# RMS-normalised 2-D neighbourhood attention layer with gating, output projection and residual

A Trainium2 kernel in Tile, and a series of changes to it. Each change is traced through the code, then its result is given.

The kernel projects a 2048 by 1024 input to queries, keys, values and gates, with operands split into a high and a low float32r half and with a seven-product block scheme in two stages. Projected tiles go to DRAM buffers such as `qd`, `kd` and `vd`, and `must` issues a pending store before the code loads the same data back. Attention then runs over 32 cycles of one head pair and one 512-token block each, and the generators `values_left` and `outputs` supply matmuls that `feed` issues between its steps. The output stage adds the residual, normalises each row and multiplies by the gain held in `late["nf"]`. Tile derives the semaphores from tile accesses and grants a slot at each tile's first write, while the Python code sets the order of issue.

## The inputs

The reference program's inputs, by name, type and shape:

~~~text
x: float32 [1, 2048, 1024]
norm_0: float32 [1024]
w_in_0: float32 [1024, 4096]
rpb_0: float32 [16, 15, 31]
w_out_0: float32 [1024, 1024]
norm_1: float32 [1024]
w_in_1: float32 [1024, 10240]
w_out_1: float32 [1024, 1024]
norm_f: float32 [1024]
~~~

## The kernel

This version passes the check below. Parts that the changes do not touch are left out, as marked.

~~~python
from contextlib import ExitStack
import numpy as np
import concourse.bass as bass
import concourse.tile as tile
from concourse import mybir
from concourse._compat import with_exitstack
from concourse.masks import make_identity
F32 = mybir.dt.float32
F32R = mybir.dt.float32r
BF16 = mybir.dt.bfloat16
I32 = mybir.dt.int32
AF = mybir.ActivationFunctionType
OP = mybir.AluOpType
PSUM = bass.MemoryType.PSUM
DRAM = bass.MemoryType.DRAM
S, D, H, HD = 2048, 1024, 16, 64
ROWS, GW, KH, KW = 32, 64, 8, 16
NK = D // 128
NU = 4 * D // 256
NP = H // 2
EPS = 1e-6
ROOT = (0.703952253, 2.38924456)
ROOT_K = 2 * (2 * ROOT[0]) ** 2
NF_SCALE = -2 * ROOT[0] * 0.375 * ROOT_K ** 2
NEG = -1e30
RES_BUFS, RES_EARLY = 3, 1
KEY_ROWS = [(0, 11), (4, 19), (12, 27), (20, 32)]
ROW_TYPE = [0, 1, 1, 2]
COL_TYPE = [0, 1, 1, 2]
TYPE_N = [(KEY_ROWS[t][1] - KEY_ROWS[t][0]) * 24 for t in (0, 1, 3)]
TAB_AT = [6 * sum(TYPE_N[:t]) for t in range(4)]
EDGE = 8
KINDS = {"q": 0, "k": 4, "v": 8, "g": 12}
def bias_tables(rpb):
    out = []
    for t in range(3):
        T = (0, 1, 3)[t]
# ... lines 38 to 51 left out
def build(ctx, tc, x, xr, xt, wg, tab, w_out, n0, nf, out):
    nc = tc.nc
    ctx.enter_context(tc.manual_schedule())
    dram = ctx.enter_context(tc.tile_pool(name="dram", bufs=1, space=DRAM))
    qd = [dram.tile([128, S], F32, name=f"qd{p}") for p in range(NP)]
    kd = [dram.tile([128, S], F32, name=f"kd{p}") for p in range(NP)]
    sgd = [dram.tile([128, S], F32, name=f"sgd{p}") for p in range(NP)]
    vd = [dram.tile([4, S, 128], F32, name=f"vd{u}") for u in range(2)]
    ogd = [dram.tile([128, 4, NP, 128], F32, name=f"ogd{T}") for T in range(4)]
    def pool(name, bufs):
        p = ctx.enter_context(tc.tile_pool(name=name, bufs=bufs))
        return lambda shape, dt, nm: p.tile(shape, dt, name=nm, tag=name)
    one = ctx.enter_context(tc.tile_pool(name="one", bufs=1))
# ... lines 65 to 71 left out
    def vh(shape, dt, nm):
        if not vhalf:
            t = vp([128, 1024], dt, nm)
            vhalf.extend((t[:, :512], t[:, 512:]))
        return vhalf.pop(0)
# ... lines 77 to 82 left out
    def sixths():
        t = pt([128, 3072], F32R, "sixths")
        return [t[:, i * 512:i * 512 + 512] for i in range(6)]
# ... lines 86 to 88 left out
    tiny = ctx.enter_context(tc.tile_pool(name="tiny", bufs=6))
    banks = ctx.enter_context(tc.tile_pool(name="banks", bufs=8, space=PSUM))
    def bank(n, name):
        return banks.tile([128, n], F32, name=name, tag="bank")
# ... lines 93 to 97 left out
    ident = one.tile([128, 128], F32, name="ident")
    make_identity(nc, ident)
    ones = one.tile([128, 128], F32, name="ones")
    nc.vector.memset(ones, 1.0)
    onesr = one.tile([128, 128], F32R, name="onesr")
    rt = one.tile([128, 16], F32, name="rt")
    rth = one.tile([128, 8], F32, name="rth")
    g0 = one.tile([128, NK], F32, name="g0")
    accs = [one.tile([128, 512], F32, name=f"acc{i}") for i in range(2)]
    nc.scalar.dma_start(g0, n0)
    def rsqrt(y, m, n):
        h = tiny.tile([128, 8], I32, name="h")[:, :n]
        a = tiny.tile([128, 8], F32, name="a")[:, :n]
        nc.vector.tensor_scalar(h, m.bitcast(I32), 1, None, op0=OP.arith_shift_right)
        nc.vector.tensor_scalar(y.bitcast(I32), h, -1, 0x5F3759DF, op0=OP.mult, op1=OP.add)
        for _ in range(3):
            nc.vector.tensor_tensor(a, y, y, OP.mult)
            nc.vector.scalar_tensor_tensor(a, a, -0.5, m, op0=OP.mult, op1=OP.mult)
            nc.vector.scalar_tensor_tensor(y, a, 1.5, y, op0=OP.add, op1=OP.mult)
    hh, hl = {}, {}
    rb = {}
    raws, wh, wl, asked_at = {}, {}, {}, {}
    woh, wol = {}, {}
    def load_item(it):
        kind, a, b = it
        t = raws[it] = raw([128, 512], F32, "raw")
        asked_at[it] = now()
        if kind == "x":
            nc.sync.dma_start(t, xt[a * 128:(a + 1) * 128, b * 512:(b + 1) * 512])
        elif kind == "w":
            nc.sync.dma_start(t, wg[a[0], :, 512 * b:512 * b + 512])
        else:
            nc.sync.dma_start(t, w_out[a * 128:(a + 1) * 128, b * 512:(b + 1) * 512])
    def use_item(it):
        kind, a, b = it
        state["event"] = clock[0]
        t = raws.pop(it)
        if kind == "x":
            normed("x%d1" % (a // 4 + 1), b, a % 4, t)
            split_to(hh[a, b], hl[a, b], t, None)
        elif kind == "w":
            t = t.rearrange("p (k c) -> p k c", c=256)
            if a[0] == WV[0]:
                wh[b], wl[b] = wp([128, 2, 512], F32R, "wh"), wp([128, 2, 512], F32R, "wl")
            o = (a[0] - WV[0]) * 256
            split_to(wh[b][:, :, o:o + 256], wl[b][:, :, o:o + 256], t, None)
        else:
            h, l = xs([128, 512], F32R, "woh"), xs([128, 512], F32R, "wol")
            woh[a, b], wol[a, b] = h, l
            nc.scalar.activation(h, t, AF.Copy)
            nc.vector.tensor_tensor(l, t, h.bitcast(F32), OP.subtract)
    rows = {}
    def square(t, half, tile_):
        c = t // 4
        if c not in rows:
            rows[c] = tiny.tile([128, 8], F32, name="ss")
        i = 2 * (t % 4) + half
        nc.scalar.activation(tile_, tile_, AF.Square, accum_out=rows[c][:, i:i + 1])
    def stats(c):
        ss = rows.pop(c)
        m = tiny.tile([128, 8], F32, name="m")[:, :4]
        nc.vector.tensor_tensor(m, ss[:, 0:8:2], ss[:, 1:8:2], OP.add)
        nc.vector.tensor_scalar(m, m, 1.0 / D, EPS, op0=OP.mult, op1=OP.add)
        rsqrt(rt[:, 4 * c:4 * c + 4], m, 4)
        if c < 2:
            nc.vector.tensor_scalar(rth[:, 4 * c:4 * c + 4], rt[:, 4 * c:4 * c + 4], 0.5, None, op0=OP.mult)
    dgs = {}
    def diagonal(c):
        dg = ev([128, 512], F32, "dg")
        for i in range(4):
            nc.vector.tensor_scalar(dg[:, i * 128:(i + 1) * 128], ident, rt[:, 4 * c + i:4 * c + i + 1], None,
                                    op0=OP.mult)
        dgs[c] = h, l = ev([128, 512], F32R, "dgh"), ev([128, 512], F32R, "dgl")
        nc.scalar.activation(h, dg, AF.Copy)
        nc.vector.tensor_tensor(l, dg, h.bitcast(F32), OP.subtract)
    def spread_rstd(c):
        p = bank(512, "prb")
        h, l = dgs.pop(c)
        nc.tensor.matmul(p, onesr, h, start=True, stop=False)
        nc.tensor.matmul(p, onesr, l, start=False, stop=True)
        rb[c] = rbp([128, 512], F32, "rb")
        if c < 2:
            nc.scalar.activation(lay("k", rb[c]), of("k", p), AF.Copy)
        else:
            nc.scalar.activation(rb[c], p, AF.Copy)
    def reorder_rstd(c):
        t = rbp([128, 512], F32, "rb")
        nc.scalar.activation(t.rearrange("p (s r c) -> p s r c", r=8, c=8),
                             rb[c].rearrange("p (r s c) -> p s r c", s=8, c=8), AF.Copy)
        rb[c] = t
    units_two = [(k, j) for j in range(4) for k in "kqg"]
    attending = [False]
    WV = KINDS["v"] + 2, 1
    items = [("w", (WV[0] + a, 1), b) for b in range(4) for a in range(2)]
    items += [("x", b, 3) for b in range(4)] + [("o", a, b) for b in range(2) for a in range(NK)]
    AHEAD = 5
    clock = [0.0]
    runs = [0]
    def now():
        return clock[0] + 26 * runs[0]
    state = dict(used=0, loaded=0, done=8, event=0.0)
    def may_use(it):
        return it[0] != "o" or state["done"] >= 12 + 4 * it[2]
    def load_ahead():
        while state["loaded"] < min(len(items), state["used"] + AHEAD):
            load_item(items[state["loaded"]])
            state["loaded"] += 1
    def consume(n, asked=False, turn=False):
        for _ in range(n):
            load_ahead()
            if attending[0] and not asked and not turn:
                return
            if state["used"] == len(items) or not may_use(items[state["used"]]):
                return
            if attending[0] and now() - asked_at[items[state["used"]]] < 36 and not asked:
                return
            it = items[state["used"]]
            state["used"] += 1
            use_item(it)
    def need(it):
        while it in items[state["used"]:]:
            before = state["used"]
            consume(1, True)
            assert state["used"] > before, (it, items[state["used"]])
    def of(kind, t):
        return t.rearrange("p (r c s) -> p r s c", c=8, s=8) if kind == "k" else t.rearrange("p (n s) -> p s n", s=8)
    def lay(kind, t):
        return t.rearrange("p (r s c) -> p r s c", s=8, c=8) if kind == "k" else t.rearrange("p (s n) -> p s n", s=8)
    later = []
    def store(key, lag, f):
        n = len(later)
        while n and later[n - 1][0] > clock[0] + lag:
            n -= 1
        later.insert(n, (clock[0] + lag, key, f))
    def due(n):
        clock[0] += n
        while later and later[0][0] <= clock[0]:
            later.pop(0)[2]()
    written = set()
    def must(*keys):
        assert all(k in written for k in keys), keys
        for n in range(len(later) - 1, -1, -1):
            if later[n][1] in keys:
                for _ in range(n + 1):
                    later.pop(0)[2]()
                break
    def evac(kind, hp, c, p, then):
        tmp = ev([128, 512], F32, "tmp")
        nc.vector.tensor_tensor(lay(kind, tmp), of(kind, p), lay(kind, rb[c]), OP.mult)
        then.append(lambda: give(kind, hp, c, tmp))
# ... lines 248 to 263 left out
    def evac_v(u, t, p):
        v = ev([128, 512], F32, "v")
        nc.scalar.activation(v, p, AF.Copy, scale=rth[:, t:t + 1] if t < 8 else 0.5)
        dst = vd[u].rearrange("h n d -> n h d")[t * 128:t * 128 + 128]
        written.add(("v", u, t))
        store(("v", u, t), 8, lambda: nc.sync.dma_start(dst, v.rearrange("p (h d) -> p h d", h=4)))
# ... lines 270 to 273 left out
    def seven_products(us, c0, X1, also):
        seq = [(n, P) for n in range(len(us)) for P in order7]
        last = len(us) - 1
        A, F, B, U = {}, {}, {}, {}
        made = [0]
        def load_w(n, f):
            A[n, f] = raw([128, 512], F32, "raw")
            k, j = us[n]
            b = 512 * quarter[f]
            nc.sync.dma_start(A[n, f], wg[KINDS[k] + j, :, b:b + 512])
        def form(n, P):
            src = A[n, uses[P][0]]
            F[n, P] = t = wp([128, 2, 512], F32R, "f")
            split_to(t[:, 0], t[:, 1], src, HD ** -0.5 if us[n][0] == "q" else None)
        def sum_(n, f):
            a, b, o = {"S1": ("A21", "A22", OP.add), "S2": ("S1", "A11", OP.subtract),
                       "S3": ("A11", "A21", OP.subtract), "S4": ("A12", "S2", OP.subtract)}[f]
            A[n, f] = xp([128, 512], F32, "s") if f in ("S1", "S2") else A[n, {"S3": "A21", "S4": "A12"}[f]]
            nc.vector.tensor_tensor(A[n, f], A[n, a], A[n, b], o)
# ... lines 293 to 305 left out
        def keep(n):
            kind = us[n][0]
            U[n, 1] = ep([128, 512], F32, "p1")
            nc.scalar.activation(lay(kind, U[n, 1]), of(kind, B[n, 1]), AF.Copy)
        def add(n, i, P):
            kind = us[n][0]
            U[n, i] = xp([128, 512], F32, "u")
            nc.vector.tensor_tensor(lay(kind, U[n, i]), of(kind, B[n, P]), lay(kind, U[n, 1]), OP.add)
        def out_(n, a, c, P, u, then):
            kind, j = us[n]
            tmp = ev([128, 512], F32, "tmp")
            nc.vector.tensor_tensor(lay(kind, tmp), of(kind, B[n, P]), lay(kind, u), OP.add)
            if c0 == 0:
                nc.gpsimd.tensor_tensor(tmp, tmp, rb[c], OP.mult)
            then.append(lambda: give(kind, 2 * j + a, c, tmp))
        def ahead(i, lead=6):
            n, j = divmod(i, 7)
            if j == 5 and n + 2 <= last:
                for f in ("A21", "A22", "A11"):
                    load_w(n + 2, f)
            if j == 0 and n + 1 <= last:
                load_w(n + 1, "A12")
            while made[0] < len(seq) and made[0] <= i + lead:
                form(*seq[made[0]])
                made[0] += 1
            f = {0: "S1", 1: "S2", 2: "S3", 4: "S4"}.get(j)
            if f and n + 1 <= last:
                sum_(n + 1, f)
        def run():
            then = []
            for i, (n, P) in enumerate(seq):
                product(n, P)
                kind, j = us[n]
                now, then = then, []
                if P == 1:
                    keep(n)
                elif P == 6:
                    add(n, "2", 6)
                elif P == 2:
                    if c0 == 0:
                        evac(kind, 2 * j, c0, B[n, 2], then)
                    else:
                        then.append(lambda kind=kind, j=j, p=B[n, 2]: give(kind, 2 * j, c0, p, True))
                elif P == 7:
                    add(n, "3", 7)
                elif P == 5:
                    out_(n, 1, c0 + 1, 5, U[n, "3"], then)
                elif P == 4:
                    out_(n, 1, c0, 4, U[n, 1], then)
                elif P == 3:
                    out_(n, 0, c0 + 1, 3, U[n, "2"], then)
                for f in now:
                    f()
                ahead(i)
                also(n - last, i - 7 * n)
            for f in then:
                f()
        return ahead, run
    def gain(f, k):
        r = 4 * (int(f[1]) - 1) + k
        return g0[:, r:r + 1]
    def load_x(c0, f, k, to, cols=slice(0, 512)):
        r, c = int(f[1]) - 1, int(f[2]) - 1 + c0
        nc.sync.dma_start(to[:, cols], xt[(4 * r + k) * 128:(4 * r + k + 1) * 128, c * 512 + cols.start:c * 512 + cols.stop])
    def normed(f, c, k, t):
        nc.vector.scalar_tensor_tensor(t, t, gain(f, k), rb[c], op0=OP.mult, op1=OP.mult)
    def split_to(h, l, t, scale):
        if scale is None:
            nc.scalar.activation(h, t, AF.Copy)
            nc.vector.tensor_tensor(l, t, h.bitcast(F32), OP.subtract)
        else:
            nc.scalar.activation(h, t, AF.Copy, scale=scale)
            nc.vector.scalar_tensor_tensor(l, t, scale, h.bitcast(F32), op0=OP.mult, op1=OP.subtract)
    VR, W = {}, {}
    def load_v0(u, a, b, t=None, cols=slice(0, 512), by=nc.sync):
        key = u, a, b
        if key not in VR:
            VR[key] = t or raw([128, 512], F32, "raw")
        o = 512 * b
        by.dma_start(VR[key][:, cols], wg[KINDS["v"] + 2 * u + a, :, o + cols.start:o + cols.stop])
# ... lines 386 to 400 left out
    def values_of(X1, u, ts, ks):
        for t in ts:
            if ks[0] == 0:
                ps[t] = bank(512, "pv")
        for k in ks:
            x = X1["B%d%d" % (k // 4 + 1, ts[0] // 4 % 2 + 1)][k % 4]
            h, l = W[u, k // 2][0][:, k % 2], W[u, k // 2][1][:, k % 2]
            for m, (a, b) in enumerate(((x[0], h), (x[0], l), (x[1], h))):
                for t in ts:
                    o = slice(t % 4 * 128, t % 4 * 128 + 128)
                    nc.tensor.matmul(ps[t], a[:, o], b, start=k == 0 and m == 0, stop=k == NK - 1 and m == 2)
                    due(1)
    def fours(p, n, dt):
        t = p([128, n * 512], dt, "four")
        return [t[:, i * 512:i * 512 + 512] for i in range(n)]
    def places_of(slots):
        for a in slots:
            yield from fours(*a, F32R) if isinstance(a, tuple) else [a]
# ... lines 419 to 421 left out
    def stage_one():
# ... lines 423 to 433 left out
        def load(f, k):
            load_x(0, f, k, land[f][k])
        def split(f, t, k, scale=None):
            if f == "T1":
                X1.setdefault(f, []).append((xs([128, 512], F32R, "h"), xs([128, 512], F32R, "l")))
            elif f[0] == "T":
                X1.setdefault(f, []).append((next(slots), next(slots)))
            split_to(*X1[f][k], t, scale and gain(scale, k))
        rows_in = {}
        def load_rows(*hs):
            for t, j in hs:
                rows_in[t, j] = row_at.pop(0)
                nc.sync.dma_start(rows_in[t, j], xr[t * 128:t * 128 + 128, 512 * j:512 * j + 512])
        def square_rows(*hs):
            for t, j in hs:
                row_at.append(rows_in.pop((t, j)))
                square(t, j, row_at[-1])
# ... lines 451 to 597 left out
        def tile_v(t, *do):
            values_of(X1, 1, (t,), range(NK))
            for f in do:
                f()
        def t4():
            for k in range(4):
                d = land["x21"][k]
                nc.vector.scalar_tensor_tensor(d, d, gain("x21", k), land["x11"][k], op0=OP.mult, op1=OP.subtract)
        def some(f, x, *ks):
            return lambda: [split(f, land[x][k], k) for k in ks]
        def slot(*is_):
            return lambda: [ahead(i, -1) for i in is_]
        def t1(*ks):
            return lambda: [split("T1", land["x12"][k], k, "x11") for k in ks]
        v = lambda t: lambda: evac_v(1, t, ps[t])
        tile_v(4, some("T2", "x11", 0, 1, 2, 3))
        tile_v(5, v(4), t4, slot(-9), some("T3", "x22", 0, 1))
        tile_v(6, v(5), some("T3", "x22", 2, 3), slot(-8, -7))
        tile_v(7, v(6), lambda: diagonal(0), some("T4", "x21", 0), slot(-6))
        tile_v(0, v(7), lambda: spread_rstd(0), some("T4", "x21", 1), lambda: diagonal(1))
        tile_v(1, v(0), lambda: spread_rstd(1), t1(0, 1, 2))
        tile_v(2, v(1), t1(3), some("T4", "x21", 2, 3))
        values_of(X1, 1, (3,), (0, 1))
        v(2)()
        ahead(-5)
        values_of(X1, 1, (3,), (2, 3))
        ahead(-4)
        ahead(-3)
        values_of(X1, 1, (3,), (4, 5))
        ahead(-2)
        values_of(X1, 1, (3,), (6, 7))
        ahead(-1)
        v(3)()
        run()
    def stage_two():
        x12, x11, x21 = L2["x12"], L2["x11"], L2["x21"]
        x22 = [xp([128, 512], F32, "land") for _ in range(4)]
        sixth = sixths()
        for k in range(4):
            load_x(2, "x22", k, x22[k])
        slots = {"T2": places_of([(emp, 4)] + [(kp, 2)] * 2),
                 "T3": places_of([(sp, 1)] * 2 + sixth),
                 "T4": places_of([(vh, 1)] * 4 + [(emp, 4)])}
        def also(n, i):
            if then:
                then.pop(0)()
            if n == 0:
                if i == 0:
                    load_ahead()
                if i in (1, 2, 3, 4):
                    consume(1)
                if i == 5:
                    consume(2)
                if i == 3:
                    for f in (load_tab(0, 0), load_k(0, 0), load_q(0, 0)):
                        f()
        ahead, run = seven_products(units_two, 2, X2, also)
        def pair(u, ts, *do):
            for b in range(4):
                values_of(X2, u, ts, (2 * b, 2 * b + 1))
                if b < len(do):
                    do[b]()
        def both(*fs):
            return lambda: [f() for f in fs]
        def block(f, x, *ks):
            def g():
                if f not in X2:
                    X2[f] = [(xs([128, 512], F32R, "h"), xs([128, 512], F32R, "l")) for _ in range(4)]
                for k in ks:
                    normed(f, 3, k, x[k])
                    split_to(*X2[f][k], x[k], None)
            return g
        def w(u, b):
            return lambda: [split_v(u, a, b) for a in range(2)]
        def lw(u, *bs):
            return lambda: [load_v0(u, a, b) for b in bs for a in range(2)]
        def v(u, *ts):
            return lambda: [evac_v(u, t, ps[t]) for t in ts]
        def t123(*ks):
            def g():
                for k in ks:
                    a, b, c = x11[k], x12[k], x22[k]
                    e = nc.gpsimd if k == 3 else nc.vector
                    e.tensor_tensor(c, c, b, OP.subtract)
                    e.tensor_tensor(b, b, a, OP.subtract)
                    e.tensor_tensor(a, a, c, OP.add)
            return g
        def t4(*ks):
            def g():
                for k in ks:
                    nc.gpsimd.tensor_tensor(x21[k], x21[k], x11[k], OP.subtract)
            return g
        def form(f, x, *ks):
            def g():
                for k in ks:
                    h, l = next(slots[f]), next(slots[f])
                    X2.setdefault(f, []).append((h, l))
                    split_to(h, l, x[k], None)
            return g
        def t1(*ks):
            def g():
                for k in ks:
                    split_to(*X2["B12"][k], x12[k], None)
                X2["T1"] = X2["B12"]
            return g
        pair(0, (8, 9), both(w(0, 3), lambda: spread_rstd(3)), block("B12", x12, 0, 1), block("B12", x12, 2, 3),
             block("B22", x22, 0, 1))
        pair(0, (12, 13), both(v(0, 8, 9), block("B22", x22, 2, 3)), both(t123(0), t123(3)), t123(1), t123(2))
        pair(0, (14, 15), v(0, 12, 13), form("T3", x22, 0, 1), both(form("T3", x22, 2, 3), lambda: ahead(-9, -1)),
             form("T2", x11, 0, 1))
        pair(0, (10, 11), both(v(0, 14, 15), form("T2", x11, 2, 3), lambda: ahead(-8, -1)), both(lambda: ahead(-7, -1), t1(0, 1)),
             both(lambda: ahead(-6, -1), lambda: ahead(-5)), both(lambda: ahead(-4), lambda: ahead(-3), lambda: ahead(-2)))
        ahead(-1)
        then = [both(v(0, 10, 11), t1(2, 3)), both(t4(0, 1, 2, 3), form("T4", x21, 0)), form("T4", x21, 1, 2), form("T4", x21, 3)]
        for k in range(4):
            hh[k, 2], hl[k, 2] = X2["B11"][k]
            hh[k, 3], hl[k, 3] = X2["B12"][k]
            hh[4 + k, 2], hl[4 + k, 2] = X2["B21"][k]
            hh[4 + k, 3], hl[4 + k, 3] = X2["B22"][k]
        run()
    def values_left():
        for t in range(8, 16):
            c, o = t // 4, slice(t % 4 * 128, t % 4 * 128 + 128)
            p = bank(512, "pv")
            if t == 13:
                late_loads()
                for k in range(RES_EARLY):
                    load_res(*turns_[k])
            for k in range(NK):
                if t == 15 and k in (2, 4) and og_ready(k // 2 - 1):
                    more_og()
                for a in range(2):
                    need(("w", (WV[0] + a, 1), k // 2))
                need(("x", k, c))
                h, l = wh[k // 2][:, k % 2], wl[k // 2][:, k % 2]
                for m, (x_, w_) in enumerate(((hh[k, c], h), (hh[k, c], l), (hl[k, c], h))):
                    nc.tensor.matmul(p, x_[:, o], w_, start=k == 0 and m == 0, stop=k == NK - 1 and m == 2)
                    yield 1
            state["event"] = clock[0]
            evac_v(1, t, p)
            state["done"] = t + 1
    KT, VT, QT, EM, SG = {}, {}, {}, {}, {}
    LAST, stored_at = {}, {}
    order = [(p, T) for T in range(4) for p in range(NP)]
    pairs = [(p, T, (h, h + 1)) for p, T in order for h in (0, 2)]
    N = len(pairs)
    lastp = {T: p for p, T in order}
    def slot(T, p):
        return 7 if p == lastp[T] else p - (p > lastp[T])
    def load_k(p, T):
        r0, r1 = KEY_ROWS[T]
        must(*[("k", p, c) for c in range(r0 // 8, (r1 + 7) // 8)])
        def keys():
            KT[p, T] = t = kp([128, 1024], F32, "kt")
            n0, n1 = max(r0 * GW - EDGE, 0), min(r1 * GW + EDGE, S)
            a = EDGE - (r0 * GW - n0)
            if r0 == 0:
                nc.gpsimd.memset(t[:, :a], 0.0)
            if r1 == ROWS:
                nc.gpsimd.memset(t[:, a + n1 - n0:a + n1 - n0 + EDGE], 0.0)
            nc.sync.dma_start(t[:, a:a + n1 - n0], kd[p][:, n0:n1])
        return keys
    def load_q(p, T):
        must(("q", p, T))
        def queries():
            QT[p, T] = t = qp([128, 512], F32, "qt")
            nc.sync.dma_start(t, qd[p][:, T * 512:T * 512 + 512])
        return queries
    def load_v(p, T):
        r0, r1 = KEY_ROWS[T]
        must(*[("v", p // 4, t) for t in range(r0 // 2, (r1 + 1) // 2)])
        rows = vd[p // 4][p % 4].rearrange("(k s) d -> k s d", s=8)[8 * r0:8 * r1]
        VT[p, T] = t = vp([128, 1024], F32, "vt").rearrange("p (s d) -> p s d", s=8)
        nc.sync.dma_start(t[:8 * (r1 - r0)], rows)
    def load_sg(p, T):
        must(("g", p, T))
        SG[p, T] = sp([128, 512], F32, "sgt")
        nc.sync.dma_start(SG[p, T], sgd[p][:, T * 512:T * 512 + 512])
    def load_tab(p, T):
        ty = ROW_TYPE[T]
        def table():
            n = TYPE_N[ty]
            t = emp([128, 2160], F32, "em")[:, :6 * n]
            for c in range(6):
                EM[p, T, c // 2, c % 2] = t[:, c * n:c * n + n]
            nc.sync.dma_start(t, tab[p, :, TAB_AT[ty]:TAB_AT[ty] + 6 * n])
        return table
    X, PT, O, ST = {}, {}, {}, {}
    def scores(i, between=None):
# ... lines 787 to 801 left out
        ST[i] = st = tiny.tile([128, 12], F32, name="st")
# ... lines 803 to 814 left out
    def normalise(i):
        st = ST.pop(i)
        nc.vector.reciprocal(st[:, 8:12], st[:, 4:8])
        for j, C in enumerate(pairs[i][2]):
            for s in range(2):
                o = 8 + 2 * j + s
                nc.gpsimd.tensor_scalar(X[i, C][s], X[i, C][s], st[:, o:o + 1], 1.0, op0=OP.mult, op1=OP.mult)
    def turns(m):
# ... lines 823 to 826 left out
        for j in range(3):
# ... lines 828 to 836 left out
            for h in range(2):
                c = slice(cs[h][0], cs[h][-1] + 1)
                (nc.vector.tensor_copy if h else lambda o, i_: nc.scalar.activation(o, i_, AF.Copy))(
                    to[:k, :, 2 - j, c, h], at[h][:k, :, c])
    def values(m):
        p, T = order[m]
        k = 8 * (KEY_ROWS[T][1] - KEY_ROWS[T][0])
        o = bank(512, "o")
        vt = VT.pop((p, T))
        t = PT.pop(m).rearrange("p (s b q) -> p s b q", s=2, q=64)
        for C in range(4):
            X.pop((2 * m + C // 2, C))
        for strip in range(8):
            g0, g1 = max(strip - 1, 0), min(strip + 1, 7)
            b = 9 * g0 + 8 * (1 - strip)
            for s in range(2):
                nc.tensor.matmul(o[s * 64:s * 64 + 64, g0 * 64:g1 * 64 + 64].rearrange("d (g q) -> d g q", q=64),
                                 vt[:k, strip, s * 64:s * 64 + 64], t[:k, s, b:b + 9 * (g1 - g0) + 1:9],
                                 start=strip == 0, stop=strip == 7, skip_group_check=True)
        og = ev([128, 512], F32, "og")
        nc.vector.tensor_tensor(og, o, SG.pop((p, T)), OP.mult)
        def keep():
            nc.sync.dma_start(ogd[T][:, :, slot(T, p)], og.rearrange("p (i q) -> p i q", i=4))
            written.add(("og", p, T))
            stored_at[p, T] = clock[0]
        def direct():
            t = lp([128, 512], F32R, "last")
            LAST[T] = h, l = t[:, :256], t[:, 256:]
            nc.scalar.activation(h, og[:, :256], AF.Copy)
            nc.vector.tensor_tensor(l, og[:, :256], h.bitcast(F32), OP.subtract)
        if T == 3 and p == lastp[T]:
            store(("last", T), 2, direct)
        store(("og", p, T), 4, keep)
    late = {}
    def late_loads():
        for j in range(2):
            nc.sync.dma_start(accs[j], bass.AP(tensor=nf.tensor, offset=nf.offset + 512 * j,
                                               ap=[[0, 128], [1, 512]]))
            store(("nf", j), 40, lambda j=j: nc.scalar.activation(accs[j], accs[j], AF.Copy, scale=float(D) ** 0.5 * NF_SCALE))
        late["nf"] = accs
    RES, G, Y = {}, {}, {}
    tiles = S // 128
    def parts(n):
        T, i = divmod(n, 4)
        return NK - 1 if T == 3 and i < 2 else NK
    def og_ready(n):
        T = n // 4
        return all(("og", p, T) in written and clock[0] - stored_at[p, T] >= 12 for p in range(NP)
                   if slot(T, p) < parts(n))
    def whole(n):
        return parts(n) == NK or n // 4 in LAST
    def load_og(n):
        T, i = divmod(n, 4)
        must(*[("og", p, T) for p in range(NP) if slot(T, p) < parts(n)])
        G[n] = t = wp([128, NK, 128], F32, "ograw")
        nc.sync.dma_start(t[:, :parts(n)], ogd[T][:, i, :parts(n)])
    def load_res(n, j):
        RES[n, j] = rbp([128, 512], F32, "xr")
        nc.sync.dma_start(RES[n, j], x[n * 128:n * 128 + 128, 512 * j:512 * j + 512])
    def split_og(n):
        t = G[n]
        state["event"] = clock[0]
        h, l = wp([128, NK, 128], F32R, "gh"), wp([128, NK, 128], F32R, "gl")
        for j in range(2):
            s = slice(4 * j, min(4 * j + 4, parts(n)))
            nc.scalar.activation(h[:, s], t[:, s], AF.Copy)
            nc.vector.tensor_tensor(l[:, s], t[:, s], h[:, s].bitcast(F32), OP.subtract)
        G[n] = [(h[:, i], l[:, i]) for i in range(parts(n))]
        if parts(n) < NK:
            q = slice(n % 4 * 128, n % 4 * 128 + 128)
            G[n].append((LAST[n // 4][0][:, q], LAST[n // 4][1][:, q]))
    squared = [0]
    def add_rows(n, j, ps):
        xr = RES.pop((n, j))
        state["event"] = clock[0]
        if j == 0:
            Y[n] = [], tiny.tile([128, 8], F32, name="st3")
        y, st = (raw if j else ev)([128, 512], F32, "y"), Y[n][1]
        Y[n][0].append(y)
        if n == tiles - 1:
            cut = [slice(0, 256), slice(256, 512)] if j else [slice(0, 512)]
            for s in cut:
                nc.vector.tensor_tensor(y[:, s], ps[:, s], xr[:, s], OP.add)
            for k, s in enumerate(cut):
                to = st[:, (j if k == 0 else 5):(j if k == 0 else 5) + 1]
                nc.scalar.activation(xr[:, s], y[:, s], AF.Square, scale=0.5 ** 0.5, accum_out=to)
            if j == 0:
                nc.vector.tensor_scalar(st[:, 6:7], st[:, 0:1], 0.5 * D * EPS, None, op0=OP.add)
                nc.scalar.activation(st[:, 7:8], st[:, 6:7], AF.Sqrt)
            else:
                nc.vector.tensor_scalar(st[:, 7:8], st[:, 1:2], st[:, 6:7], None, op0=OP.add)
            w = (raw if j else ev)([128, 512], F32, "yw")
            nc.vector.scalar_tensor_tensor(w, y, 0.5 ** 0.5 / NF_SCALE, late["nf"][j], op0=OP.mult, op1=OP.mult)
            Y[n][0][j] = w
            squared[0] += 1
            return
        nc.vector.tensor_tensor(y, ps, xr, OP.add)
        def square():
            nc.scalar.activation(xr, y, AF.Square, scale=0.5 ** 0.5, accum_out=st[:, j:j + 1])
            squared[0] += 1
        store(("y", n, j), 5, square)
    def finish(n):
        y, st = Y[n]
        h, r, a = st[:, 2:3], st[:, 3:4], st[:, 4:5]
        def root():
            if n == tiles - 1:
                nc.scalar.activation(h, st[:, 5:6], AF.Sqrt, bias=st[:, 7:8], scale=1.0)
                nc.vector.reciprocal(r, h)
                return
            nc.vector.tensor_scalar(h, st[:, 0:1], st[:, 1:2], 0.5 * D * EPS, op0=OP.add, op1=OP.add)
            nc.vector.tensor_scalar(a.bitcast(I32), h.bitcast(I32), 1, None, op0=OP.arith_shift_right)
            nc.vector.tensor_scalar(r.bitcast(I32), a.bitcast(I32), -1, 0x5EDFFFF9, op0=OP.mult, op1=OP.add)
            nc.vector.scalar_tensor_tensor(a, r, h, r, op0=OP.mult, op1=OP.mult)
            nc.vector.scalar_tensor_tensor(r, a, 0.5 * ROOT[1], r, op0=OP.subtract, op1=OP.mult)
            nc.vector.scalar_tensor_tensor(a, r, h, r, op0=OP.mult, op1=OP.mult)
            nc.vector.scalar_tensor_tensor(a, a, 10 / (3 * ROOT_K), a, op0=OP.subtract, op1=OP.mult)
            nc.vector.scalar_tensor_tensor(r, a, 5 / ROOT_K ** 2, r, op0=OP.add, op1=OP.mult)
        def scale():
            if n == tiles - 1:
                nc.scalar.activation(y[0], y[0], AF.Copy, scale=r)
                nc.vector.tensor_scalar(y[1], y[1], r, None, op0=OP.mult)
            else:
                for j in range(2):
                    nc.vector.scalar_tensor_tensor(y[j], y[j], r, late["nf"][j], op0=OP.mult, op1=OP.mult)
        def send():
            for j in range(2):
                (nc.scalar if n == tiles - 1 and j == 0 else nc.sync).dma_start(
                    out[n * 128:n * 128 + 128, 512 * j:512 * j + 512], y[j])
        if ended[0]:
            store(("y", n), 12, root)
            store(("y", n), 24, scale)
            store(("y", n), 44, send)
        else:
            roots.append((clock[0] + 8, n, root, scale, send))
    roots = []
    ended = [False]
    def run_roots():
        while roots and (roots[0][0] <= clock[0] or ended[0]):
            _, n, root, scale, send = roots.pop(0)
            root()
            store(("y", n), 9, scale)
            store(("y", n), 27, send)
    turns_ = [(0, 0), (1, 0), (2, 0), (0, 1), (1, 1), (2, 1)] + [(n, j) for n in range(3, tiles) for j in range(2)]
    place = {}
    for k, (n, j) in enumerate(turns_):
        place.setdefault(n, k)
    ready = dict(loaded=0, split=0, res=RES_EARLY)
    late["loaded_at"] = {}
    def more_og():
        n = ready["loaded"]
        load_og(n)
        late["loaded_at"][n] = now()
        ready["loaded"] += 1
    def split_rows():
        n = ready["split"]
        if n < ready["loaded"] and "turn" in ready and place[n] <= ready["turn"] + 3 and now() - late["loaded_at"][n] >= 40 and whole(n) \
                and sum(1 if hasattr(g, "rearrange") else 2 for g in G.values()) <= 6:
            split_og(n)
            ready["split"] += 1
            return True
    def outputs():
        loaded_at = late["loaded_at"]
        def more_rows():
            load_res(*turns_[ready["res"]])
            ready["res"] += 1
        def ahead(k, i=0):
            n = ready["loaded"]
            if n < tiles and place[n] <= k + 4 and og_ready(n):
                more_og()
            if ready["res"] < min(squared[0] + RES_BUFS, k + 3, len(turns_)):
                more_rows()
            n = ready["split"]
            ready["turn"] = k
            if ended[0] and n < ready["loaded"] and place[n] <= k + 2 and now() - loaded_at[n] >= 28 and whole(n):
                split_og(n)
                ready["split"] += 1
        for k, (n, j) in enumerate(turns_):
            while n >= ready["loaded"]:
                ahead(k)
                if n >= ready["loaded"]:
                    yield None
            while n >= ready["split"]:
                while not whole(ready["split"]):
                    yield None
                split_og(ready["split"])
                ready["split"] += 1
            p = bank(512, "po")
            who = {slot(n // 4, q): q for q in range(NP)}
            for i in range(NK):
                gh, gl = G[n][i]
                q = who[i]
                while (q, j) not in woh:
                    consume(1, True)
                if k < 6 and i % 2 == 0:
                    consume(1)
                nc.tensor.matmul(p, gh, woh[q, j], start=(i == 0), stop=False)
                yield 1
                nc.tensor.matmul(p, gl, woh[q, j], start=False, stop=False)
                yield 1
                nc.tensor.matmul(p, gh, wol[q, j], start=False, stop=(i == NK - 1))
                yield 1
                ahead(k, i)
            while k >= ready["res"]:
                more_rows()
            add_rows(n, j, p)
            if j == 1:
                del G[n]
                finish(n)
    cycles = len(order)
    early, end_of_it = 18.5, 24
    amount = [early] * 10
    first = 16
    amount[0] -= first / 2
    amount[1] += first
    calm_debt = 6
    amount += [(192 + 546 - sum(amount) - first - end_of_it) / (cycles - 10)] * (cycles - 10) + [end_of_it]
    fill = values_left()
    outs = outputs()
    credit = [0.0]
    alive = [True]
    def feed(n, calm=0):
        credit[0] += n
        while credit[0] > 0 or credit[0] > -calm_debt and clock[0] - state["event"] < calm:
            if alive[0]:
                got = next(fill, None)
# ... lines 1062 to 1064 left out
            else:
                got = next(outs, None)
                if got is None:
                    due(max(credit[0], 0.0))
                    credit[0] = min(credit[0], 0.0)
                    return
            credit[0] -= got
            due(got)
    def later_loads(fs, lag, step):
        for k, f in enumerate(fs):
            store(("load",), lag + k * step, f)
    def all_loads():
        while any(e[1][0] == "load" for e in later):
            later.pop(0)[2]()
    def begin(m):
        all_loads()
        if m >= 1:
            later_loads([lambda: load_sg(*order[m - 1])], 1, 0)
        if m < cycles:
            later_loads([lambda: load_v(*order[m])], 4, 0)
        if m + 1 < cycles:
            p, T = order[m + 1]
            later_loads([load_tab(p, T)], 12, 0)
            later_loads([load_k(p, T)], 14, 0)
    def middle(m):
        if m + 1 < cycles:
            later_loads([load_q(*order[m + 1])], 1, 0)
# ... lines 1092 to 1131 left out
def kernel(**inputs):
# ... lines 1133 to 1151 left out
    args = [nc.dram_tensor(f"in_{n}_dram", a.shape, mybir.dt.from_np(a.dtype), kind="ExternalInput").ap()
            for n, a in arrays.items()]
    args.append(nc.dram_tensor("out_0_dram", (S, D), F32, kind="ExternalOutput").ap())
# ... lines 1155 to 1160 left out
~~~

## The check

Each version is built for the chip and then run in the instruction-level simulator with its race detector on. The run must end, and the outputs must be finite and agree with the reference within bounds. A version can fail by a data race (a PSUM bank conflict among them), a semaphore race, a deadlock, NaN or inf, wrong values, a read of memory that it has not written, or a refusal by the build. The simulator fills memory that was never written with NaN and refuses most reads of bytes that still belong to an earlier tile. Tile gives a tile its slot at its first write; tiles of one tag take their slots in the order in which the code first writes them, while other ready work may be reordered; a deadlock over slots is found when the kernel is built.

## Change 1, to the kernel above

~~~diff
--- before.py
+++ after.py
@@ -122,9 +122,7 @@
         kind, a, b = it
         t = raws[it] = raw([128, 512], F32, "raw")
         asked_at[it] = now()
-        if kind == "x":
-            nc.sync.dma_start(t, xt[a * 128:(a + 1) * 128, b * 512:(b + 1) * 512])
-        elif kind == "w":
+        if kind == "w":
             nc.sync.dma_start(t, wg[a[0], :, 512 * b:512 * b + 512])
         else:
             nc.sync.dma_start(t, w_out[a * 128:(a + 1) * 128, b * 512:(b + 1) * 512])
@@ -132,10 +130,7 @@
         kind, a, b = it
         state["event"] = clock[0]
         t = raws.pop(it)
-        if kind == "x":
-            normed("x%d1" % (a // 4 + 1), b, a % 4, t)
-            split_to(hh[a, b], hl[a, b], t, None)
-        elif kind == "w":
+        if kind == "w":
             t = t.rearrange("p (k c) -> p k c", c=256)
             if a[0] == WV[0]:
                 wh[b], wl[b] = wp([128, 2, 512], F32R, "wh"), wp([128, 2, 512], F32R, "wl")
@@ -189,7 +184,7 @@
     attending = [False]
     WV = KINDS["v"] + 2, 1
     items = [("w", (WV[0] + a, 1), b) for b in range(4) for a in range(2)]
-    items += [("x", b, 3) for b in range(4)] + [("o", a, b) for b in range(2) for a in range(NK)]
+    items += [("o", a, b) for b in range(2) for a in range(NK)]
     AHEAD = 5
     clock = [0.0]
     runs = [0]
@@ -641,6 +636,11 @@
         def also(n, i):
             if then:
                 then.pop(0)()
+            if (n, i) == (-1, 5):
+                again = mkp([128, 3, 512], F32, "again")
+                L2["x12"] = [again[:, k] for k in range(3)] + [lp([128, 512], F32, "again")]
+                for k in range(4):
+                    load_x(2, "x12", k, L2["x12"][k])
             if n == 0:
                 if i == 0:
                     load_ahead()
@@ -724,11 +724,12 @@
                 for k in range(RES_EARLY):
                     load_res(*turns_[k])
             for k in range(NK):
-                if t == 15 and k in (2, 4) and og_ready(k // 2 - 1):
+                if t >= 14 and ready["loaded"] < 2 and og_ready(ready["loaded"]):
                     more_og()
+                if t == 15 and k in (4, 7):
+                    split_first(k // 7)
                 for a in range(2):
                     need(("w", (WV[0] + a, 1), k // 2))
-                need(("x", k, c))
                 h, l = wh[k // 2][:, k % 2], wl[k // 2][:, k % 2]
                 for m, (x_, w_) in enumerate(((hh[k, c], h), (hh[k, c], l), (hl[k, c], h))):
                     nc.tensor.matmul(p, x_[:, o], w_, start=k == 0 and m == 0, stop=k == NK - 1 and m == 2)
@@ -864,7 +865,7 @@
             LAST[T] = h, l = t[:, :256], t[:, 256:]
             nc.scalar.activation(h, og[:, :256], AF.Copy)
             nc.vector.tensor_tensor(l, og[:, :256], h.bitcast(F32), OP.subtract)
-        if T == 3 and p == lastp[T]:
+        if T in (0, 3) and p == lastp[T]:
             store(("last", T), 2, direct)
         store(("og", p, T), 4, keep)
     late = {}
@@ -878,7 +879,7 @@
     tiles = S // 128
     def parts(n):
         T, i = divmod(n, 4)
-        return NK - 1 if T == 3 and i < 2 else NK
+        return NK - 1 if T in (0, 3) and i < 2 else NK
     def og_ready(n):
         T = n // 4
         return all(("og", p, T) in written and clock[0] - stored_at[p, T] >= 12 for p in range(NP)
@@ -888,7 +889,14 @@
     def load_og(n):
         T, i = divmod(n, 4)
         must(*[("og", p, T) for p in range(NP) if slot(T, p) < parts(n)])
-        G[n] = t = wp([128, NK, 128], F32, "ograw")
+        if n == 1:
+            G[n] = [ep([128, 4, 128], F32, "ograw") for _ in range(2)]
+            for j, t in enumerate(G[n]):
+                w = min(4 * j + 4, parts(n)) - 4 * j
+                nc.sync.dma_start(t[:, :w], ogd[T][:, i, 4 * j:4 * j + w])
+            return
+        t = (wp if n else mkp)([128, NK, 128], F32, "ograw")
+        G[n] = [t[:, :4], t[:, 4:]]
         nc.sync.dma_start(t[:, :parts(n)], ogd[T][:, i, :parts(n)])
     def load_res(n, j):
         RES[n, j] = rbp([128, 512], F32, "xr")
@@ -899,8 +907,9 @@
         h, l = wp([128, NK, 128], F32R, "gh"), wp([128, NK, 128], F32R, "gl")
         for j in range(2):
             s = slice(4 * j, min(4 * j + 4, parts(n)))
-            nc.scalar.activation(h[:, s], t[:, s], AF.Copy)
-            nc.vector.tensor_tensor(l[:, s], t[:, s], h[:, s].bitcast(F32), OP.subtract)
+            r = t[j][:, :s.stop - s.start]
+            nc.scalar.activation(h[:, s], r, AF.Copy)
+            nc.vector.tensor_tensor(l[:, s], r, h[:, s].bitcast(F32), OP.subtract)
         G[n] = [(h[:, i], l[:, i]) for i in range(parts(n))]
         if parts(n) < NK:
             q = slice(n % 4 * 128, n % 4 * 128 + 128)
@@ -987,10 +996,14 @@
         load_og(n)
         late["loaded_at"][n] = now()
         ready["loaded"] += 1
+    def split_first(n):
+        if ready["split"] == n < ready["loaded"] and whole(n):
+            split_og(n)
+            ready["split"] += 1
     def split_rows():
         n = ready["split"]
         if n < ready["loaded"] and "turn" in ready and place[n] <= ready["turn"] + 3 and now() - late["loaded_at"][n] >= 40 and whole(n) \
-                and sum(1 if hasattr(g, "rearrange") else 2 for g in G.values()) <= 6:
+                and sum(1 if len(g) == 2 else 2 for g in G.values()) <= 6:
             split_og(n)
             ready["split"] += 1
             return True
@@ -1043,9 +1056,9 @@
                 del G[n]
                 finish(n)
     cycles = len(order)
-    early, end_of_it = 18.5, 24
+    early, end_of_it = 16, 24
     amount = [early] * 10
-    first = 16
+    first = 14
     amount[0] -= first / 2
     amount[1] += first
     calm_debt = 6
~~~

The queued reload and split of x12 is dropped for a direct reload into `again` tiles, row-tiles 0 and 1 get `LAST[0]` and early loads and splits, and feed amounts change. Two things are to be checked: whether `hh[k, 3]` and `hl[k, 3]` for k below 4 hold normalised x12 when `values_left` reads them, and whether the `lp` and `mkp` slots are free at each first write.

`t123` runs `e.tensor_tensor(b, b, a, OP.subtract)`, so `x12[k]` becomes x12 − x11. `t1` then runs `split_to(*X2["B12"][k], x12[k], None)` and sets `X2["T1"] = X2["B12"]`, and `hh[k, 3], hl[k, 3] = X2["B12"][k]` names those same tiles. The deleted items wrote normalised x12 back into them before `need(("x", k, c))` let a matmul read. The new `load_x` fills a rebound `L2["x12"]`, but the only printed call of `normed` left is in `block`, which ran on the older list. No printed line reads the rebound one.

For t = 12 to 15, c is 3. The matmuls with k = 0 to 3 therefore take x12 − x11 for 512 of the 1024 contraction rows, and `evac_v(1, t, p)` stores wrong values for 512 tokens in `vd[1]`.

The `again` tiles in `mkp` and `lp` are written by four DMAs and read by no printed line. No later first write has a reader of them to wait for, and their slots change no value. The kernel runs on and its outputs are wrong.

Verdict: it gives wrong values.

Result: the version gave wrong values.

~~~text
output 0 (1, 2048, 1024): relative error 2.254e-01 (under 2e-2 is asked for); farthest at (0, 1944, 969): -9.267455101013184 for 10.768508911132812
~~~

## Change 2, to the kernel above

~~~diff
--- before.py
+++ after.py
@@ -888,7 +888,14 @@
     def load_og(n):
         T, i = divmod(n, 4)
         must(*[("og", p, T) for p in range(NP) if slot(T, p) < parts(n)])
-        G[n] = t = wp([128, NK, 128], F32, "ograw")
+        if n == 1:
+            G[n] = [ep([128, 4, 128], F32, "ograw") for _ in range(2)]
+            for j, t in enumerate(G[n]):
+                w = min(4 * j + 4, parts(n)) - 4 * j
+                nc.sync.dma_start(t[:, :w], ogd[T][:, i, 4 * j:4 * j + w])
+            return
+        t = (wp if n else mkp)([128, NK, 128], F32, "ograw")
+        G[n] = [t[:, :4], t[:, 4:]]
         nc.sync.dma_start(t[:, :parts(n)], ogd[T][:, i, :parts(n)])
     def load_res(n, j):
         RES[n, j] = rbp([128, 512], F32, "xr")
@@ -899,8 +906,9 @@
         h, l = wp([128, NK, 128], F32R, "gh"), wp([128, NK, 128], F32R, "gl")
         for j in range(2):
             s = slice(4 * j, min(4 * j + 4, parts(n)))
-            nc.scalar.activation(h[:, s], t[:, s], AF.Copy)
-            nc.vector.tensor_tensor(l[:, s], t[:, s], h[:, s].bitcast(F32), OP.subtract)
+            r = t[j][:, :s.stop - s.start]
+            nc.scalar.activation(h[:, s], r, AF.Copy)
+            nc.vector.tensor_tensor(l[:, s], r, h[:, s].bitcast(F32), OP.subtract)
         G[n] = [(h[:, i], l[:, i]) for i in range(parts(n))]
         if parts(n) < NK:
             q = slice(n % 4 * 128, n % 4 * 128 + 128)
@@ -922,11 +930,10 @@
                 nc.scalar.activation(xr[:, s], y[:, s], AF.Square, scale=0.5 ** 0.5, accum_out=to)
             if j == 0:
                 nc.vector.tensor_scalar(st[:, 6:7], st[:, 0:1], 0.5 * D * EPS, None, op0=OP.add)
-                nc.scalar.activation(st[:, 7:8], st[:, 6:7], AF.Sqrt)
             else:
                 nc.vector.tensor_scalar(st[:, 7:8], st[:, 1:2], st[:, 6:7], None, op0=OP.add)
             w = (raw if j else ev)([128, 512], F32, "yw")
-            nc.vector.scalar_tensor_tensor(w, y, 0.5 ** 0.5 / NF_SCALE, late["nf"][j], op0=OP.mult, op1=OP.mult)
+            nc.vector.tensor_tensor(w, y, late["nf"][j], OP.mult)
             Y[n][0][j] = w
             squared[0] += 1
             return
~~~

Raw rows of tiles 0 and 1 are loaded into `mkp` and `ep` tiles, `G[n]` holds two views before its split, and the final tile loses one `Sqrt` and a constant factor in `w`. Two things are to be checked: whether `w` times the `r` from `finish` gives the reference scale with `late["nf"]` as stored, and whether `split_rows` counts the new `G` entries so that splitting proceeds.

`late_loads` scales the gain in place by `float(D) ** 0.5 * NF_SCALE`, so `late["nf"]` holds nf · 32 · `NF_SCALE`. `ROOT_K` is about 3.964, which makes `NF_SCALE` about −8.298. For n = 15 the squares carry `scale=0.5 ** 0.5`, and `root` takes h as the square root of half of (sum + D · EPS). `r` is therefore √2 over the root of that sum. The old factor `0.5 ** 0.5 / NF_SCALE` in `w` cancelled both constants. The new `nc.vector.tensor_tensor(w, y, late["nf"][j], OP.mult)` keeps them, and for this tile `scale` only multiplies by `r`. Both halves of the last tile come out about −11.73 times the reference. The removed `Sqrt` wrote `st[:, 7:8]`, which the j = 1 branch overwrites before `root` reads it, so it changes no value.

An unsplit `G` entry is now a list without `rearrange`, so `split_rows` counts it as 2. That can only postpone its split. `outputs` still calls `split_og(ready["split"])` without this count, so splitting proceeds, and the run ends with 128 wrong rows.

Verdict: it gives wrong values.

Result: the version gave wrong values.

~~~text
output 0 (1, 2048, 1024): relative error 3.184e+00 (under 2e-2 is asked for); farthest at (0, 1599, 753): -510.7883605957031 for 43.52804183959961
~~~

## Change 3, to the kernel above

~~~diff
--- before.py
+++ after.py
@@ -685,7 +685,7 @@
         def t4(*ks):
             def g():
                 for k in ks:
-                    nc.gpsimd.tensor_tensor(x21[k], x21[k], x11[k], OP.subtract)
+                    nc.vector.tensor_tensor(x21[k], x21[k], x11[k], OP.subtract)
             return g
         def form(f, x, *ks):
             def g():
@@ -702,8 +702,8 @@
             return g
         pair(0, (8, 9), both(w(0, 3), lambda: spread_rstd(3)), block("B12", x12, 0, 1), block("B12", x12, 2, 3),
              block("B22", x22, 0, 1))
-        pair(0, (12, 13), both(v(0, 8, 9), block("B22", x22, 2, 3)), both(t123(0), t123(3)), t123(1), t123(2))
-        pair(0, (14, 15), v(0, 12, 13), form("T3", x22, 0, 1), both(form("T3", x22, 2, 3), lambda: ahead(-9, -1)),
+        pair(0, (12, 13), both(v(0, 8, 9), block("B22", x22, 2, 3)), t123(0), t123(1), t123(2))
+        pair(0, (14, 15), both(v(0, 12, 13), t123(3)), form("T3", x22, 0, 1), both(form("T3", x22, 2, 3), lambda: ahead(-9, -1)),
              form("T2", x11, 0, 1))
         pair(0, (10, 11), both(v(0, 14, 15), form("T2", x11, 2, 3), lambda: ahead(-8, -1)), both(lambda: ahead(-7, -1), t1(0, 1)),
              both(lambda: ahead(-6, -1), lambda: ahead(-5)), both(lambda: ahead(-4), lambda: ahead(-3), lambda: ahead(-2)))
~~~

The `t4` subtractions move from GpSimd to the vector engine, and `t123(3)`, still on GpSimd, is issued at the start of the following pair. Two things are to be checked: whether `x11[3]` and `x22[3]` are final before `form` and `t4` read them, and whether `block("B22", x22, 2, 3)` has read `x22[3]` before `t123(3)` overwrites it.

`pair` calls `do[b]` in order. `t123(3)` stands in entry 0 of the (14, 15) pair and writes `x22[3]`, `x12[3]` and `x11[3]` on GpSimd. Its readers come later: `form("T3", x22, 2, 3)` in entry 2, `form("T2", x11, 2, 3)` in the next pair, `t1(2, 3)` in `then[0]`, and `t4(0, 1, 2, 3)` in `then[1]`. Tile records each as a read after a write on another engine and puts a wait before it. Within `t123(3)` the three operations chain elementwise. The Trainium skill's GPSIMD page gives each core its own 16 partitions, so of the results made within `t123(3)` a core reads only those it wrote itself.

`block("B22", x22, 2, 3)` is in entry 0 of the (12, 13) pair, four entries earlier. It normalises `x22[3]` in place, and `split_to` then reads it once on the scalar and once on the vector engine. The first subtraction of `t123(3)` overwrites that tile, so it waits for both reads. Neither needs anything from `t123(3)`, and the wait ends. The value matmuls read `X2["B22"]`, which are separate tiles.

Verdict: it passes the check.

Result: the version passed the check.
